# A change to a kernel

A Trainium2 kernel in raw Bass. Each change is traced through the code before it is run; then its result is given, and at the end why.

## The inputs

From the reference program:

~~~python
D_MODEL = 1024
BATCH = 1
SEQ = 256
DEPTH = 2
RMS_EPS = 1e-6
CHUNK = 128
A_HEADS = 4
A_HEAD_DIM = D_MODEL // 8
A_WIDTH = A_HEADS * A_HEAD_DIM
B_GROUP = 16
B_WIDTH = D_MODEL // 2
B_GROUPS = B_WIDTH // B_GROUP
B_STATE = 64
DT_MIN = 1e-3
DT_MAX = 1e-1
AB_IN = 2 * A_WIDTH + B_WIDTH
AB_OUT = A_WIDTH + B_WIDTH
C_HEADS = 8
QK_NOPE = 128
QK_ROPE = 64
V_HEAD = 128
Q_LORA = 384
KV_LORA = 256
C_IN = Q_LORA + KV_LORA + QK_ROPE
ROPE_THETA = 10000.0
Q_BLOCK = 128
D_FF = 2816
N_EXPERTS = 8
TOP_K = 2
D_FF_EXPERT = 3584
MOE_BLOCK = 128
kernel_name = "hybrid_sgu_s5_mla_moe_encoder"
~~~

The reference program's inputs, by name, type and shape:

~~~text
x: float32 [1, 256, 1024]
c: float32 [1, 1024]
ada_w: float32 [2, 1024, 6144]
ada_b: float32 [2, 6144]
norm_mix_g: float32 [2, 1024]
norm_ffn_g: float32 [2, 1024]
final_g: float32 [1024]
ab_w_in: float32 [1, 1024, 1536]
sgu_v_g: float32 [1, 4, 128]
sgu_w_s: float32 [1, 4, 128, 128]
sgu_b_s: float32 [1, 4, 128]
s5_lam_re: float32 [1, 2, 32, 64]
s5_lam_im: float32 [1, 2, 32, 64]
s5_log_dt: float32 [1, 2, 32]
s5_b_re: float32 [1, 2, 32, 64, 16]
s5_b_im: float32 [1, 2, 32, 64, 16]
s5_c_re: float32 [1, 2, 32, 16, 64]
s5_c_im: float32 [1, 2, 32, 16, 64]
s5_d: float32 [1, 512]
s5_w_glu: float32 [1, 512, 512]
ab_w_out: float32 [1, 1024, 1024]
ffn_w1: float32 [1, 1024, 2816]
ffn_w3: float32 [1, 1024, 2816]
ffn_w2: float32 [1, 2816, 1024]
mla_w_in: float32 [1, 1024, 704]
mla_q_norm_g: float32 [1, 384]
mla_kv_norm_g: float32 [1, 256]
mla_w_uq: float32 [1, 384, 1536]
mla_w_ukv: float32 [1, 256, 2048]
mla_w_o: float32 [1, 1024, 1024]
moe_w_router: float32 [1, 1024, 8]
moe_w1: float32 [1, 8, 1024, 3584]
moe_w3: float32 [1, 8, 1024, 3584]
moe_w2: float32 [1, 8, 3584, 1024]
~~~

## The kernel

This version passes the check below. Parts that the changes do not touch are left out, as marked.

~~~python
import concourse.bass as bass
from concourse import mybir
from contextlib import ExitStack
F32 = mybir.dt.float32
I32 = mybir.dt.int32
ALU = mybir.AluOpType
ACT = mybir.ActivationFunctionType
AX = mybir.AxisListType
P = 128
D, T = 1024, 256
KD, TT = D // P, T // P
EPS = 1e-6
HEADS_A = 4
STATE, GROUPS = 64, 32
QUADS = 4
S5_TILES = 32
BATCHES = S5_TILES // 2
F_DENSE = 2816 // P
HEADS, QT, KVT = 8, 3, 2
SCALE = (128 + 64) ** -0.5
E_N = 8
F_CHUNKS = 3584 // 512
SPILL = 3
BLOCKS = E_N + SPILL
SLOTS, ITEM = 7, 4096
TWO_PI = 6.283185307179586
ROUND = 12582912.0
ROUND12 = 3072.0
OFF = 4096.0
SIZES = ([8 * 512] * 4 + [8 * 512] * 3 + [8 * 512] * 20 + [4 * 512] + [8 * 512] * 2
# ... lines 31 to 33 left out
I_MOE = 55
MOE_ITEMS = 3 * F_CHUNKS
COLS = {}
def _cols(table, spec):
    at = 0
    for name, n in spec:
        table[name] = (at, at + n)
        at += n
    return at
N_KEEP = _cols(COLS, [("c", 8), ("ada_b", 96), ("g_mix", 16), ("g_ffn", 16), ("g_fin", 8), ("g_sgu", 4),
                      ("d_skip", 4), ("g_q", 3), ("g_kv", 2), ("half_pi", 1), ("ident", P), ("step", 8), ("down", 8)])
COLS_A = {}
N_A = _cols(COLS_A, [("b_re", 8 * P), ("b_im", 8 * P), ("c_re", S5_TILES * 32), ("c_im", S5_TILES * 32),
                     ("lam_re", 32), ("lam_im", 32), ("log_dt", 32), ("w_s", 512), ("b_s", 512), ("iota", T)])
COLS_C = {}
N_C = _cols(COLS_C, [("cos", T), ("sin", T), ("rot", P)])
COLS_D = {}
N_D = _cols(COLS_D, [("router", 64), ("iota_s", P), ("tri", P)])
def trunk(nc, x_in, keep_in, a_in, c_in, d_in, pre_in, moe_in, out, upto=4):
    ctx = ExitStack()
    with ctx:
        def sb(name, shape, dt=F32):
            return ctx.enter_context(nc.sbuf_tensor(name, shape, dt))
        def sem(name):
            return ctx.enter_context(nc.semaphore(name))
# ... lines 59 to 62 left out
        keep = sb("keep", [P, N_KEEP])
        ones = sb("ones", [P, P])
        cs = sb("cs", [P, KD])
        mod = sb("mod", [P, 96])
        gain = sb("gain", [P, 4, KD])
        var = sb("var", [P, T])
        rstd = sb("rstd", [P, T])
        ARENA = 17288
        arena = sb("arena", [P, ARENA])
        psum = ctx.enter_context(nc.psum_tensor("psum", [P, 8, 512], F32))
        bank = [psum[:, i, :] for i in range(8)]
        def kp(name):
            a, b = COLS[name]
            return keep[:, a:b]
        ident = kp("ident")
        class Phase:
            def __init__(self):
                self.at = 0
            def cut(self, *shape):
                n = 1
                for s in shape:
                    n *= s
                v = arena[:, self.at:self.at + n]
                self.at += n
                assert self.at <= ARENA, self.at
                if len(shape) == 2:
                    v = v.rearrange("p (a b) -> p a b", a=shape[0])
                if len(shape) == 3:
                    v = v.rearrange("p (a b c) -> p a b c", a=shape[0], b=shape[1])
                return v
        ph = Phase()
        pa = ph.cut(N_A)
        def ka(name):
            a, b = COLS_A[name]
            return pa[:, a:b]
        b_re = ka("b_re").rearrange("p (a b) -> p a b", a=8)
        b_im = ka("b_im").rearrange("p (a b) -> p a b", a=8)
        c_re = ka("c_re").rearrange("p (a b) -> p a b", a=32)
        c_im = ka("c_im").rearrange("p (a b) -> p a b", a=32)
        w_s = ka("w_s").rearrange("p (a b) -> p a b", a=4)
# ... lines 103 to 115 left out
        part = ph.cut(2, T)
        xre = ph.cut(2, 2, T)
        xim = ph.cut(2, 2, T)
        row = ph.cut(2, 512)
        mod_rows = [ph.cut(P), rstd[:, 0:P], rstd[:, P:2 * P]]
        ab = h
        t1, t2, zr, zi = (sq[:, 2 * i:2 * i + 2, :] for i in range(4))
        s_tmp = sq[:, 0:2, :]
        ph = Phase()
        silu_f = ph.cut(4, T)
        act_f = ph.cut(4, T)
        ph = Phase()
        pc = ph.cut(N_C)
# ... lines 129 to 144 left out
        ph = Phase()
        pd = ph.cut(N_D)
# ... lines 147 to 166 left out
        spill_int = ctx.enter_context(nc.sbuf_tensor("spill_int", [1, 8], I32))
# ... lines 168 to 170 left out
        act_own, dve_own, pool_own = sem("act_own"), sem("dve_own"), sem("pool_own")
        cs_ready, ones_ready = sem("cs_ready"), sem("ones_ready")
        sq_ready, ss_ready, var_ready, rstd_ready, xn_ready, h_act, h_dve = (
            sem(n) for n in ("sq_ready", "ss_ready", "var_ready", "rstd_ready", "xn_ready", "h_act", "h_dve"))
        row_ready, row_copied = sem("row_ready"), sem("row_copied")
        row_sent = [sem("row_sent0"), sem("row_sent1")]
        modc_ready, mod_ready = sem("modc_ready"), sem("mod_ready")
        uvb_ready, uvb_act = sem("uvb_ready"), sem("uvb_act")
        rev_ready = sem("rev_ready")
        vvar_ready, vstd_ready, v_ready = sem("vvar_ready"), sem("vstd_ready"), sem("v_ready")
# ... lines 181 to 183 left out
        vw_ready, vw_used, xs_ready, c_done, yq_ready, tab_used = (
            sem(n) for n in ("vw_ready", "vw_used", "xs_ready", "c_done", "yq_ready", "tab_used"))
# ... lines 186 to 200 left out
            sem(n) for n in ("eup", "esilu", "eact", "etr", "etr_copied", "ydone", "ye_act", "ye_dve", "sc_mm", "y_added"))
        moe_done = sem("moe_done")
        stored = sem("stored")
        modr = [sem("modrows_a"), sem("modrows_b"), sem("modrows_c")]
        block = ctx.enter_context(nc.Block())
        def ada_place(a):
            return (0, 4 * a) if a < 4 else (1, 4 * (a - 4)) if a < 12 else (2, 4 * (a - 12))
        SS_BANK = [2, 4, 0, 6, 0]
        N_NORM = {1: 1, 2: 2, 3: 3, 4: 4}[upto]
        def job_out(job):
            if job < 4:
                return qn[:, 2 * job:2 * job + 2, :]
            if job < 6:
                return qr[:, 2 * (job - 4):2 * (job - 4) + 2, :]
            if job < 10:
                return kn[:, 2 * (job - 6):2 * (job - 6) + 2, :]
            return vv[:, (job - 10) // 2, ((job - 10) % 2) * 512:((job - 10) % 2) * 512 + 512]
        def pick_at(b, i):
            flat = pick.rearrange("p a b c -> p (a b c)")
            return flat[:, bass.ds(b * (TT * P) + i * P, P)]
        def spread_at(b):
            flat = spread.rearrange("p a b -> p (a b)")
            return flat[:, bass.ds(b * T, T)]
        @block.sync
        def _(eng):
            eng.dma_start(keep[:, :], keep_in).then_inc(keep_s, 16)
            eng.dma_start(x[:, :, :], x_in).then_inc(x_in_s, 16)
            limit = [0, 30, 48, 55, 55][upto]
            for i in range(limit):
                if i >= SLOTS:
                    eng.wait_ge(items_used, i - SLOTS + 1)
                n = SIZES[i]
                eng.dma_start(ring[:, i % SLOTS, 0:n], pre_in[i, :, 0:n]).then_inc(item_in[i % SLOTS], 16)
                if i == 3:
                    eng.dma_start(pa, a_in).then_inc(pa_s, 16)
            if upto == 4:
                def expert_items(e, b):
                    for m in range(MOE_ITEMS):
                        i = I_MOE + m
                        eng.wait_ge(items_used, b * MOE_ITEMS + (i - SLOTS + 1))
                        eng.dma_start(ring[:, i % SLOTS, :], moe_in[e, m]).then_inc(item_in[i % SLOTS], 16)
                expert_items(0, 0)
                with eng.Fori(1, E_N) as b:
# ... lines 244 to 254 left out
        def _(eng):
            own = [0]
            def link(ins):
                own[0] += 1
                ins.then_inc(pool_own, 1)
                eng.wait_ge(pool_own, own[0])
            eng.wait_ge(pa_s, 16)
            eng.wait_ge(angle_ready, 1)
            for b in range(BATCHES):
                q, dr, jp = b // 4, (b // 2) % 2, b % 2
                tiles = [dr * 16 + q * 4 + 2 * jp + i for i in range(2)]
                for i, t in enumerate(tiles):
                    eng.tensor_scalar(part[:, i, :], iota_t, thi[:, t:t + 1], None, ALU.mult)
                    ins = eng.tensor_scalar(whole[:, i, :], iota_t, th[:, t:t + 1], ROUND, ALU.mult, ALU.add)
# ... lines 269 to 279 left out
            if upto >= 3:
                eng.wait_ge(x_updated, 2 * KD)
                eng.dma_start(pc, c_in).then_inc(pc_s, 16)
            if upto == 4:
                eng.wait_ge(x_updated, 3 * KD)
                eng.dma_start(pd, d_in).then_inc(pd_s, 16)
        @block.scalar
        def _(eng):
            own = [0]
            def link(ins):
                own[0] += 1
                ins.then_inc(act_own, 1)
                eng.wait_ge(act_own, own[0])
            def copy_row(a):
                eng.wait_ge(row_ready, a + 1)
                if a >= 2:
                    eng.wait_ge(row_sent[a % 2], 16 * (a // 2))
                eng.activation(row[0:1, a % 2, :], bank[a % 2][0:1, :], ACT.Copy).then_inc(row_copied, 1)
                eng.wait_ge(row_copied, a + 1)
                t, r = ada_place(a)
                eng.dma_start(mod_rows[t][r:r + 4, :], row[0:1, a % 2, :].rearrange("o (a b) -> o a b", a=4))\
                    .then_inc(row_sent[a % 2], 16)
            def norm(n, final=False):
                if n == 0:
                    eng.wait_ge(x_in_s, 16)
                else:
                    eng.wait_ge(x_updated, KD * n)
                eng.activation(sq[:, :, :], x[:, :, :], ACT.Square).then_inc(sq_ready, 1)
                if n == 0:
                    return
                norm_root(n)
                norm_apply(n, final)
            def norm_root(n):
                eng.wait_ge(var_ready, n + 1)
                eng.activation(rstd[:, :], var[:, :], ACT.Sqrt).then_inc(rstd_ready, 1)
            def norm_apply(n, final=False):
                if final:
                    return
                eng.wait_ge(xn_ready, n + 1)
                eng.wait_ge(mod_ready, 1 + (n > 0))
                sh = (n // 2) * 48 + (n % 2) * 24
                for k in range(0, KD, 2):
                    ins = eng.activation(h[:, k, :], sq[:, k, :], ACT.Identity, bias=mod[:, sh + k:sh + k + 1],
                                         scale=gain[:, n, k:k + 1])
                ins.then_inc(h_act, 1)
            eng.wait_ge(keep_s, 16)
            eng.activation(cs[:, :], kp("c"), ACT.Silu).then_inc(cs_ready, 1)
            norm(0)
            for a in range(4):
                copy_row(a)
            norm_root(0)
            eng.wait_ge(pa_s, 16)
            link(eng.activation(dt, ka("log_dt"), ACT.Exp))
            eng.wait_ge(sc1_ready, 1)
            eng.activation(mag, tmp_a, ACT.Exp).then_inc(exps_ready, 1)
            eng.wait_ge(angle_ready, 1)
            eng.activation(s1, th, ACT.Sin, scale=TWO_PI)
            link(eng.activation(tmp_b, th, ACT.Abs))
            eng.activation(c1, tmp_b, ACT.Sin, bias=kp("half_pi"), scale=-TWO_PI).then_inc(exps_ready, 1)
            norm_apply(0)
            for i in range(2):
                eng.wait_ge(uvb_ready, i + 1)
                eng.activation(ua[:, 2 * i:2 * i + 2, :], bank[2 + i][:, :].rearrange("p (a b) -> p a b", a=2),
# ... lines 343 to 346 left out
            for i in range(2):
                eng.wait_ge(uvb_ready, i + 5)
                eng.activation(ub[:, 2 * i:2 * i + 2, :], bank[6 + i][:, :].rearrange("p (a b) -> p a b", a=2),
                               ACT.Copy).then_inc(uvb_act, 1)
            eng.wait_ge(vvar_ready, 1)
            eng.activation(vstat, vstat, ACT.Sqrt).then_inc(vstd_ready, 1)
            def tables(b):
                eng.wait_ge(turn_ready, b + 1)
                if b >= 2:
                    eng.wait_ge(tab_used, b - 1)
                link(eng.activation(tab_s[:, b % 2], turn[:, b % 2], ACT.Sin, scale=TWO_PI))
                link(eng.activation(turn[:, b % 2], turn[:, b % 2], ACT.Abs))
                eng.activation(tab_c[:, b % 2], turn[:, b % 2], ACT.Sin, bias=kp("half_pi"), scale=-TWO_PI)\
                    .then_inc(tab_ready, 1)
            tables(0)
            tables(1)
            a = 4
            for b in range(BATCHES):
                for _ in range(2 if b < 4 else 1):
                    copy_row(a)
                    a += 1
                if b + 2 < BATCHES:
                    tables(b + 2)
            eng.wait_ge(yq_ready, QUADS)
# ... lines 371 to 376 left out
            if upto >= 2:
                for f in range(F_DENSE):
                    eng.wait_ge(up_ready, f + 1)
                    if f >= 4:
                        eng.wait_ge(actf_ready, f - 3)
                    eng.activation(silu_f[:, f % 4, :], bank[f % 4][:, 0:T], ACT.Silu).then_inc(silu_ready, 1)
                norm(2, upto == 2)
            if upto >= 3:
                for i in range(3):
                    eng.wait_ge(z_ready, i + 1)
                    eng.activation(z[:, 2 * i:2 * i + 2, :], bank[1 + i][:, :].rearrange("p (a b) -> p a b", a=2),
                                   ACT.Copy).then_inc(z_act, 1)
                eng.wait_ge(z_act, 3)
                eng.activation(sq[:, 0:5, :], z[:, 0:5, :], ACT.Square).then_inc(zsq_ready, 1)
                eng.wait_ge(zvar_ready, 1)
                eng.activation(rstd2, var2, ACT.Sqrt).then_inc(zstd_ready, 1)
                for job in range(0, 14, 2):
                    eng.wait_ge(qk_mm, job + 1)
                    eng.activation(job_out(job), bank[job % 4][:, :] if job >= 10 else
                                   bank[job % 4][:, :].rearrange("p (a b) -> p a b", a=2), ACT.Copy).then_inc(qk_act, 1)
                for hd in range(HEADS + 1):
                    if hd < HEADS:
# ... lines 399 to 406 left out
                    if hd >= 1:
# ... lines 408 to 411 left out
                        eng.activation(probs_t[:, g % 2], bank[2 + g % 2][:, :].rearrange("p (a b) -> p a b", a=2),
                                       ACT.Copy).then_inc(pt_ready, 1)
                norm(3, upto == 3)
            if upto == 4:
# ... lines 416 to 425 left out
                with eng.Fori(0, more + E_N) as b:
                    eng.wait_ge(hg_mm, b * 2 + 1)
                    eng.activation(hg[:, 0:4, :], bank[6][:, :].rearrange("p (a b) -> p a b", a=4), ACT.Copy).then_inc(hg_act, 1)
                    def silu(c):
                        eng.wait_ge(eup, b * F_CHUNKS + c + 1)
                        if c >= 2:
                            eng.wait_ge(eact, b * F_CHUNKS + c - 1)
                        eng.activation(silu_e[:, c % 2, :], bank[2 * (c % 2)][:, :], ACT.Silu).then_inc(esilu, 1)
                    silu(0)
                    silu(1)
                    for c in range(F_CHUNKS):
                        eng.wait_ge(etr, b * F_CHUNKS + c + 1)
                        eng.activation(act_t[:, c % 2, :], bank[6 + c % 2][:, :], ACT.Copy).then_inc(etr_copied, 1)
                        if c + 2 < F_CHUNKS:
                            silu(c + 2)
                    eng.wait_ge(ydone, b + 1)
                    eng.activation(ye[:, 0:512], bank[4][:, :], ACT.Copy).then_inc(ye_act, 1)
                norm(4, True)
        @block.vector
        def _(eng):
            own = [0]
            def link(ins):
                own[0] += 1
                ins.then_inc(dve_own, 1)
                eng.wait_ge(dve_own, own[0])
            def norm(n, final=False):
                eng.wait_ge(ss_ready, n + 1)
                link(eng.tensor_scalar(var[:, :], bank[SS_BANK[n]][:, 0:T], 1.0 / D, EPS, ALU.mult, ALU.add))
                eng.reciprocal(var[:, :], var[:, :]).then_inc(var_ready, 1)
                if n == 0:
                    return
                norm_apply(n, final)
            def norm_apply(n, final=False):
                eng.wait_ge(rstd_ready, n + 1)
                eng.tensor_tensor(sq[:, :, :], x[:, :, :], rstd[:, :].unsqueeze(1).to_broadcast([P, KD, T]), ALU.mult)\
                    .then_inc(xn_ready, 1)
                eng.wait_ge(xn_ready, n + 1)
                if final:
                    for k in range(KD):
                        ins = eng.tensor_scalar(h[:, k, :], sq[:, k, :], kp("g_fin")[:, k:k + 1], None, ALU.mult)
                else:
                    sh = (n // 2) * 48 + (n % 2) * 24
                    for k in range(1, KD, 2):
                        ins = eng.tensor_scalar(h[:, k, :], sq[:, k, :], gain[:, n, k:k + 1], mod[:, sh + k:sh + k + 1],
                                                ALU.mult, ALU.add)
                ins.then_inc(h_dve, 1)
            def make_gain(n):
                sc = (n // 2) * 48 + (n % 2) * 24 + 8
                g = kp("g_mix" if n % 2 == 0 else "g_ffn")[:, (n // 2) * 8:(n // 2) * 8 + 8]
                return eng.scalar_tensor_tensor(gain[:, n, :], mod[:, sc:sc + 8], 1.0, g, ALU.add, ALU.mult)
            def residual(count, gate_at, base_bank, ready, done):
                for m in range(KD):
                    eng.wait_ge(ready, done(m))
                    eng.scalar_tensor_tensor(x[:, m, :], bank[base_bank + m // 2][:, (m % 2) * T:(m % 2) * T + T],
                                             mod[:, gate_at + m:gate_at + m + 1], x[:, m, :], ALU.mult, ALU.add)\
                        .then_inc(x_updated, 1)
            eng.memset(ones[:, :], 1.0).then_inc(ones_ready, 1)
            eng.wait_ge(keep_s, 16)
            norm(0)
            eng.wait_ge(pa_s, 16)
            eng.wait_ge(act_own, 1)
            eng.tensor_tensor(tmp_a, ka("lam_re"), dt, ALU.mult).then_inc(sc1_ready, 1)
            link(eng.tensor_tensor(th, ka("lam_im"), dt, ALU.mult))
            link(eng.tensor_scalar(th, th, 1.0 / TWO_PI, None, ALU.mult))
            link(eng.tensor_scalar(tlo, th, ROUND, ROUND, ALU.add, ALU.subtract))
            link(eng.tensor_tensor(th, th, tlo, ALU.subtract))
            link(eng.tensor_scalar(thi, th, ROUND12, ROUND12, ALU.add, ALU.subtract))
            eng.tensor_tensor(tlo, th, thi, ALU.subtract).then_inc(angle_ready, 1)
            eng.wait_ge(modc_ready, 1)
            link(eng.tensor_tensor(mod[:, 0:16], bank[3][:, 0:16], kp("ada_b")[:, 0:16], ALU.add))
            link(make_gain(0))
            eng.sem_inc(mod_ready, 1)
            norm_apply(0)
            eng.wait_ge(exps_ready, 2)
            link(eng.tensor_tensor(s1, s1, mag, ALU.mult))
            link(eng.tensor_tensor(c1, c1, mag, ALU.mult))
# ... lines 502 to 537 left out
            eng.wait_ge(vstd_ready, 1)
            eng.tensor_tensor(v8, v8, vstat.unsqueeze(2).to_broadcast([P, 8, P]), ALU.mult).then_inc(v_ready, 1)
            def gating():
                for g in range(HEADS_A):
                    eng.wait_ge(s_ready, g // 2 + 1)
                    src = bank[6 + g // 2][:, (g % 2) * T:(g % 2) * T + T].rearrange("p (a b) -> p a b", a=TT)
                    dst = s_tmp[:, g % 2, :].rearrange("p (a b) -> p a b", a=TT)
                    link(eng.scalar_tensor_tensor(dst, src, kp("g_sgu")[:, g:g + 1],
                                                  b_s[:, g, :].unsqueeze(1).to_broadcast([P, TT, P]), ALU.mult, ALU.add))
                    ins = eng.tensor_tensor(ab[:, g, :], ua[:, g, :], s_tmp[:, g % 2, :], ALU.mult)
                    link(ins)
                eng.sem_inc(s_used, 1)
            gating()
            def combine(q):
                eng.wait_ge(c_done, 4 * (q + 1))
                yb = bank[6 + q % 2]
                link(eng.scalar_tensor_tensor(ab[:, 4 + q, :], ub[:, q, :], kp("d_skip")[:, q:q + 1], yb[:, 0:T],
                                              ALU.mult, ALU.add))
                eng.tensor_tensor(ab[:, 4 + q, :], ab[:, 4 + q, :], yb[:, T:2 * T][:, ::-1], ALU.add).then_inc(yq_ready, 1)
                eng.wait_ge(yq_ready, q + 1)
            for b in range(BATCHES):
# ... lines 559 to 563 left out
                s, c = tab_s[:, b % 2], tab_c[:, b % 2]
                eng.wait_ge(vw_ready, b + 1)
                eng.wait_ge(tab_ready, b + 1)
                eng.tensor_tensor(zr, v_ps, c, ALU.mult)
# ... lines 568 to 585 left out
                eng.wait_ge(tab_used, b + 1)
                eng.tensor_tensor(xim[:, b % 2], t1, t2, ALU.add).then_inc(xs_ready, 1)
                eng.wait_ge(xs_ready, b + 1)
                if b % 4 == 0 and b:
                    combine(b // 4 - 1)
            combine(QUADS - 1)
            eng.wait_ge(modc_ready, 3)
            eng.tensor_tensor(mod[:, 16:48], bank[0][:, 0:32], kp("ada_b")[:, 16:48], ALU.add)
            link(eng.tensor_tensor(mod[:, 48:96], bank[1][:, 0:48], kp("ada_b")[:, 48:96], ALU.add))
            make_gain(1)
            make_gain(2)
            link(make_gain(3))
# ... lines 598 to 670 left out
                def best(src, m, first):
                    link(eng.tensor_reduce(top[:, m, :], src, AX.X, ALU.max))
                    link(eng.tensor_tensor(is1, src, top[:, m, :].unsqueeze(2).to_broadcast(b3), ALU.is_equal))
                    link(eng.tensor_tensor(key, is1, down, ALU.mult))
                    link(eng.tensor_reduce(top[:, m + 1, :], key, AX.X, ALU.max))
                    link(eng.tensor_tensor(first, key, top[:, m + 1, :].unsqueeze(2).to_broadcast(b3), ALU.is_equal))
# ... lines 677 to 747 left out
        def _(eng):
            def item(i, k):
                eng.wait_ge(item_in[i % SLOTS], 16 * (i // SLOTS + 1))
                n = SIZES[i]
                return ring[:, i % SLOTS, 0:n].rearrange("p (k n) -> p k n", k=k)
            def norm_sum(n):
                eng.wait_ge(sq_ready, n + 1)
                for k in range(KD):
                    ins = eng.matmul(bank[SS_BANK[n]][:, 0:T], ones[:, :], sq[:, k, :], start=k == 0, stop=k == KD - 1)
                ins.then_inc(ss_ready, 1)
            def ada(a):
                i = a if a < 4 else I_ADA2 + a - 4
                w = item(i, KD)
                if a >= 2:
                    eng.wait_ge(row_copied, a - 1)
                for k in range(KD):
                    ins = eng.matmul(bank[a % 2][0:1, :], cs[:, k:k + 1], w[:, k, :], start=k == 0, stop=k == KD - 1)
                ins.then_inc(row_ready, 1)
                eng.wait_ge(row_ready, a + 1)
                eng.sem_inc(items_used, 1)
            def h_ready(n):
                eng.wait_ge(h_act, n + 1)
                eng.wait_ge(h_dve, n + 1)
            eng.wait_ge(ones_ready, 1)
            norm_sum(0)
            eng.wait_ge(cs_ready, 1)
            for a in range(4):
                ada(a)
            eng.wait_ge(row_sent[0], 32)
            eng.wait_ge(row_sent[1], 32)
            eng.transpose(bank[3][:, 0:16], mod_rows[0][0:16, :], ident[0:16, 0:16]).then_inc(modc_ready, 1)
            h_ready(0)
            def tiles4(i, base, ready):
                w = item(i, KD)
                for m in range(4):
                    for k in range(KD):
                        ins = eng.matmul(bank[base + m // 2][:, (m % 2) * T:(m % 2) * T + T], w[:, k, m * P:(m + 1) * P],
                                         h[:, k, :], start=k == 0, stop=k == KD - 1)
                    if m == 3:
                        ins.then_inc(items_used, 1)
                        eng.wait_ge(items_used, i + 1)
                        eng.sem_inc(ready, 1)
                    elif m == 1:
                        ins.then_inc(ready, 1)
            eng.wait_ge(mod_ready, 1)
            tiles4(I_U, 2, uvb_ready)
            w = item(I_V, KD)
# ... lines 795 to 801 left out
            def b_products(b):
                q, dr, jp = b // 4, (b // 2) % 2, b % 2
                if b == 0:
                    eng.wait_ge(uvb_act, 6)
                elif b >= 2:
                    eng.wait_ge(vw_used, b - 1)
                if dr:
                    eng.wait_ge(rev_ready, 1)
                src = ub_rev if dr else ub
                for o, mat in ((0, b_re), (T, b_im)):
                    for i in range(2):
                        r = 32 * (2 * jp + i)
                        ins = eng.matmul(bank[2 + 2 * (b % 2) + i][:, o:o + T], mat[r:r + 32, dr * 4 + q, :],
                                         src[r:r + 32, q, :], start=True, stop=True)
                ins.then_inc(vw_ready, 1)
            def c_products(b):
                q, dr, jp = b // 4, (b // 2) % 2, b % 2
                eng.wait_ge(xs_ready, b + 1)
                if q >= 2 and b % 4 == 0:
                    eng.wait_ge(yq_ready, q - 1)
                for i in range(2):
                    r, t = 32 * (2 * jp + i), dr * 16 + q * 4 + 2 * jp + i
                    o = bank[6 + q % 2][r:r + 32, dr * T:(dr + 1) * T]
                    eng.matmul(o, c_re[:, t, :], xre[:, b % 2, i, :], start=True, stop=False, tile_position=(0, r))
                    ins = eng.matmul(o, c_im[:, t, :], xim[:, b % 2, i, :], start=False, stop=True, tile_position=(0, r))
                ins.then_inc(c_done, 1)
            b_products(0)
            b_products(1)
            a = 4
            for b in range(BATCHES):
                for _ in range(2 if b < 4 else 1):
                    ada(a)
                    a += 1
                    if a == 5:
                        eng.wait_ge(v_ready, 1)
                        for g in range(HEADS_A):
                            for i in range(TT):
# ... lines 839 to 845 left out
                c_products(b)
                if b + 2 < BATCHES:
                    b_products(b + 2)
            eng.wait_ge(row_copied, 24)
            for s in row_sent:
                eng.wait_ge(s, 16 * 12)
            eng.transpose(bank[0][:, 0:32], mod_rows[1][0:32, :], ident[0:32, 0:32]).then_inc(modc_ready, 1)
            eng.transpose(bank[1][:, 0:48], mod_rows[2][0:48, :], ident[0:48, 0:48]).then_inc(modc_ready, 1)
            eng.wait_ge(gelu_ready, 1)
            w = item(I_GLU, 4)
            for m in range(4):
# ... lines 857 to 862 left out
            eng.sem_inc(items_used, 1)
            def project(first, src, base, count):
                for i in range(2):
                    w = item(first + i, KD)
                    for m in range(4):
                        t = 4 * i + m
                        for k in range(KD):
                            ins = eng.matmul(bank[base + t // 2][:, (t % 2) * T:(t % 2) * T + T], w[:, k, m * P:(m + 1) * P],
                                             src[:, k, :], start=k == 0, stop=k == KD - 1)
                        if t % 2:
                            ins.then_inc(proj_ready, 2)
                    eng.wait_ge(proj_ready, count + 4 * i + 4)
                    eng.sem_inc(items_used, 1)
# ... lines 876 to 937 left out
                def job_begin(job):
                    if job >= 4:
                        if job % 2 == 0:
                            eng.wait_ge(qk_act, job // 2 - 1)
                        else:
                            eng.wait_ge(qk_dve, job // 2 - 1)
                def two_tiles(job, w, kt, src0, col):
                    job_begin(job)
                    for i in range(2):
                        for k in range(kt):
                            ins = eng.matmul(bank[job % 4][:, i * T:(i + 1) * T], w[:, k, col + i * P:col + (i + 1) * P],
                                             z[:, src0 + k, :], start=k == 0, stop=k == kt - 1)
                    ins.then_inc(qk_mm, 1)
# ... lines 951 to 976 left out
                def scores(hd):
                    if hd >= 2:
                        eng.wait_ge(exp_ready, hd - 1)
                    r = 64 * (hd % 2)
                    for i in range(TT):
                        o = bank[hd % 2][:, i * T:(i + 1) * T]
                        eng.matmul(o, qn[:, hd, i * P:(i + 1) * P], kn[:, hd, :], start=True, stop=False)
                        ins = eng.matmul(o, qr[r:r + 64, hd // 2, i * P:(i + 1) * P], k_rope[r:r + 64, :], start=False, stop=True)
                    ins.then_inc(score_ready, 1)
                def turn_probs(hd):
                    eng.wait_ge(probs_ready, hd + 1)
                    if hd >= 2:
                        eng.wait_ge(pt_ready, hd - 1)
                    for kt in range(TT):
                        for i in range(TT):
                            ins = eng.transpose(bank[2 + hd % 2][:, kt * T + i * P:kt * T + (i + 1) * P],
                                                probs[:, hd % 2, i, kt * P:(kt + 1) * P], ident)
                    ins.then_inc(pt_mm, 1)
                def values(hd):
                    eng.wait_ge(pt_ready, hd + 1)
                    if hd >= 2:
                        eng.wait_ge(o_ready, hd - 1)
                    for kt in range(TT):
                        ins = eng.matmul(bank[4 + hd % 2][:, 0:T], vv[:, kt, hd * P:(hd + 1) * P], probs_t[:, hd % 2, kt, :],
                                         start=kt == 0, stop=kt == TT - 1)
                    ins.then_inc(o_mm, 1)
# ... lines 1003 to 1045 left out
                    def e_item(m, k):
                        i = I_MOE + m
                        eng.wait_ge(item_in[i % SLOTS], b * (16 * MOE_ITEMS // SLOTS) + 16 * (i // SLOTS + 1))
                        return ring[:, i % SLOTS, :].rearrange("p (k n) -> p k n", k=k)
# ... lines 1050 to 1072 left out
                    def e_turn(c):
                        eng.wait_ge(eact, b * F_CHUNKS + c + 1)
                        if c >= 1:
                            eng.wait_ge(etr_copied, b * F_CHUNKS + c)
                        for f in range(4):
                            ins = eng.transpose(bank[6 + c % 2][:, f * P:(f + 1) * P], act_e[:, c % 2, f * P:(f + 1) * P], ident)
                        ins.then_inc(etr, 1)
# ... lines 1080 to 1112 left out
UP_ITEM, DOWN_ITEM, MOE_ORDER = [0] * F_CHUNKS, [0] * F_CHUNKS, []
# ... lines 1114 to 1122 left out
def layout(inp):
# ... lines 1124 to 1126 left out
    def col(v):
        return np.asarray(v, f).reshape(-1, P).T
    def tiles(w, n):
        k = w.shape[0] // P
        return w.reshape(k, P, w.shape[1]).transpose(1, 0, 2).reshape(P, -1)
    out = {}
    out["x"] = np.ascontiguousarray(a["x"][0].T.reshape(KD, P, T).transpose(1, 0, 2))
    keep = np.zeros((P, N_KEEP), f)
    def put(dst, table, name, v):
        s, e = table[name]
        dst[:, s:e] = v
# ... lines 1138 to 1149 left out
    put(keep, COLS, "down", np.arange(E_N, 0, -1, dtype=f)[None, :])
    out["keep"] = keep
    pa = np.zeros((P, N_A), f)
    for name, src in (("b_re", a["s5_b_re"][0]), ("b_im", a["s5_b_im"][0])):
        m = np.zeros((4, 2, 16, 2, 4, 2, STATE), f)
        s = src.reshape(2, 4, 4, 2, STATE, 16)
        for g in range(2):
            m[:, g, :, :, :, g, :] = s[:, :, :, g].transpose(2, 4, 0, 1, 3)
        put(pa, COLS_A, name, m.reshape(P, -1))
    for name, src in (("c_re", a["s5_c_re"][0]), ("c_im", a["s5_c_im"][0])):
        m = np.zeros((2, STATE, S5_TILES, 2, 16), f)
        s = src.reshape(S5_TILES, 2, 16, STATE)
# ... lines 1162 to 1171 left out
    pc = np.zeros((P, N_C), f)
    inv = 10000.0 ** (-np.arange(0, 64, 2, dtype=f) / f(64))
    ang = np.arange(T, dtype=f)[None, :] * inv.astype(f)[:, None]
    put(pc, COLS_C, "cos", np.tile(np.cos(ang), (4, 1)))
    put(pc, COLS_C, "sin", np.tile(np.concatenate([-np.sin(ang), np.sin(ang)]), (2, 1)))
# ... lines 1177 to 1181 left out
    pd = np.zeros((P, N_D), f)
# ... lines 1183 to 1186 left out
    pre = np.zeros((I_MOE, P, ITEM), f)
    def item(i, w):
        pre[i, :, 0:w.shape[1]] = w
# ... lines 1190 to 1200 left out
        cut = slice(j * 512, min((j + 1) * 512, F_DENSE * P))
# ... lines 1202 to 1214 left out
    moe = np.zeros((E_N, MOE_ITEMS, P, ITEM), f)
# ... lines 1216 to 1223 left out
def program(nc, shapes, upto=4):
    args = [nc.dram_tensor(f"in_{n}", s, F32, kind="ExternalInput").ap() for n, s in shapes.items()]
    out = nc.dram_tensor("out_0", (P, KD, T), F32, kind="ExternalOutput").ap()
    trunk(nc, *args, out, upto=upto)
def kernel(**inputs):
    import numpy as np
    import concourse.bacc as bacc
    from concourse.bass_utils import run_bass_kernel_spmd
    arrays = layout(inputs)
    nc = bacc.Bacc("TRN2", target_bir_lowering=False, num_devices=1)
    program(nc, {n: arrays[n].shape for n in ("x", "keep", "pa", "pc", "pd", "pre", "moe")})
    r = run_bass_kernel_spmd(nc, [{f"in_{n}": v for n, v in arrays.items()}], core_ids=[0])
    y = np.asarray(r.results[0]["out_0"])
    return np.ascontiguousarray(y.transpose(1, 0, 2).reshape(D, T).T).reshape(1, T, D)
~~~

## The check

Each version is built for the chip and then run in the instruction-level simulator with its race detector on. The run must end, and the outputs must be finite and agree with the reference within bounds. A version can fail by a data race, a semaphore race, a deadlock, NaN or inf, wrong values, a read of memory that it has not written, or a refusal by the build. The simulator fills memory that was never written with NaN and refuses most reads of bytes that still belong to an earlier tile. The race detector takes semaphore waits and drains, with what follows from them, as order. Queue order serves between TensorE's matmuls and transposes, except in the row-tile case below; on another engine it does not order a compute instruction's write after an earlier compute instruction's read, whatever the distance. It also counts as data races, when nothing orders them, two engines on one PSUM bank and 32-partition quadrant, reads included; two matmuls from different row tiles of one tiling mode into one bank and quadrant; and two Pool instructions in which different Q7 cores both read or both write the same 16 partitions, the cores being counted from each operand's start partition. A wait on an engine's compute instruction covers its earlier compute instructions. Most reads of SBUF or PSUM bytes last written under another tensor's name are refused, padding included.

## Change 1, to the kernel above

~~~diff
--- before.py
+++ after.py
@@ -43,13 +43,13 @@
 N_KEEP = _cols(COLS, [("c", 8), ("ada_b", 96), ("g_mix", 16), ("g_ffn", 16), ("g_fin", 8), ("g_sgu", 4),
                       ("d_skip", 4), ("g_q", 3), ("g_kv", 2), ("half_pi", 1), ("ident", P), ("step", 8), ("down", 8)])
 COLS_A = {}
-N_A = _cols(COLS_A, [("b_re", 8 * P), ("b_im", 8 * P), ("c_re", S5_TILES * 32), ("c_im", S5_TILES * 32),
+N_A = _cols(COLS_A, [("c_re", S5_TILES * 32), ("c_im", S5_TILES * 32),
                      ("lam_re", 32), ("lam_im", 32), ("log_dt", 32), ("w_s", 512), ("b_s", 512), ("iota", T)])
 COLS_C = {}
 N_C = _cols(COLS_C, [("cos", T), ("sin", T), ("rot", P)])
 COLS_D = {}
 N_D = _cols(COLS_D, [("router", 64), ("iota_s", P), ("tri", P)])
-def trunk(nc, x_in, keep_in, a_in, c_in, d_in, pre_in, moe_in, out, upto=4):
+def trunk(nc, x_in, keep_in, a_in, b_in, c_in, d_in, pre_in, moe_in, out, upto=4):
     ctx = ExitStack()
     with ctx:
         def sb(name, shape, dt=F32):
@@ -63,11 +63,12 @@
         keep = sb("keep", [P, N_KEEP])
         ones = sb("ones", [P, P])
         cs = sb("cs", [P, KD])
+        cs_rows = sb("cs_rows", [P, KD, 32])
         mod = sb("mod", [P, 96])
         gain = sb("gain", [P, 4, KD])
         var = sb("var", [P, T])
         rstd = sb("rstd", [P, T])
-        ARENA = 17288
+        ARENA = 17040
         arena = sb("arena", [P, ARENA])
         psum = ctx.enter_context(nc.psum_tensor("psum", [P, 8, 512], F32))
         bank = [psum[:, i, :] for i in range(8)]
@@ -95,8 +96,6 @@
         def ka(name):
             a, b = COLS_A[name]
             return pa[:, a:b]
-        b_re = ka("b_re").rearrange("p (a b) -> p a b", a=8)
-        b_im = ka("b_im").rearrange("p (a b) -> p a b", a=8)
         c_re = ka("c_re").rearrange("p (a b) -> p a b", a=32)
         c_im = ka("c_im").rearrange("p (a b) -> p a b", a=32)
         w_s = ka("w_s").rearrange("p (a b) -> p a b", a=4)
@@ -116,8 +115,8 @@
         part = ph.cut(2, T)
         xre = ph.cut(2, 2, T)
         xim = ph.cut(2, 2, T)
-        row = ph.cut(2, 512)
-        mod_rows = [ph.cut(P), rstd[:, 0:P], rstd[:, P:2 * P]]
+        row = ph.cut(2, P)
+        b_mat = ph.cut(2, 8, P)
         ab = h
         t1, t2, zr, zi = (sq[:, 2 * i:2 * i + 2, :] for i in range(4))
         s_tmp = sq[:, 0:2, :]
@@ -173,8 +172,8 @@
         sq_ready, ss_ready, var_ready, rstd_ready, xn_ready, h_act, h_dve = (
             sem(n) for n in ("sq_ready", "ss_ready", "var_ready", "rstd_ready", "xn_ready", "h_act", "h_dve"))
         row_ready, row_copied = sem("row_ready"), sem("row_copied")
-        row_sent = [sem("row_sent0"), sem("row_sent1")]
-        modc_ready, mod_ready = sem("modc_ready"), sem("mod_ready")
+        col_ready, col_used, mod_ready = sem("col_ready"), sem("col_used"), sem("mod_ready")
+        b_loaded = [sem("b_loaded0"), sem("b_loaded1")]
         uvb_ready, uvb_act = sem("uvb_ready"), sem("uvb_act")
         rev_ready = sem("rev_ready")
         vvar_ready, vstd_ready, v_ready = sem("vvar_ready"), sem("vstd_ready"), sem("v_ready")
@@ -201,10 +200,8 @@
             sem(n) for n in ("eup", "esilu", "eact", "etr", "etr_copied", "ydone", "ye_act", "ye_dve", "sc_mm", "y_added"))
         moe_done = sem("moe_done")
         stored = sem("stored")
-        modr = [sem("modrows_a"), sem("modrows_b"), sem("modrows_c")]
         block = ctx.enter_context(nc.Block())
-        def ada_place(a):
-            return (0, 4 * a) if a < 4 else (1, 4 * (a - 4)) if a < 12 else (2, 4 * (a - 12))
+        ADA_OF = [(4 + 2 * b, 2) if b < 4 else (8 + b, 1) for b in range(BATCHES)]
         SS_BANK = [2, 4, 0, 6, 0]
         N_NORM = {1: 1, 2: 2, 3: 3, 4: 4}[upto]
         def job_out(job):
@@ -258,10 +255,16 @@
                 own[0] += 1
                 ins.then_inc(pool_own, 1)
                 eng.wait_ge(pool_own, own[0])
+            eng.dma_start(b_mat[:, 0], b_in[0]).then_inc(b_loaded[0], 16)
             eng.wait_ge(pa_s, 16)
             eng.wait_ge(angle_ready, 1)
             for b in range(BATCHES):
                 q, dr, jp = b // 4, (b // 2) % 2, b % 2
+                n = b // 2 + 1
+                if b % 2 == 0 and n < BATCHES // 2:
+                    if n >= 2:
+                        eng.wait_ge(vw_ready, 2 * (n - 1))
+                    eng.dma_start(b_mat[:, n % 2], b_in[n]).then_inc(b_loaded[n % 2], 16)
                 tiles = [dr * 16 + q * 4 + 2 * jp + i for i in range(2)]
                 for i, t in enumerate(tiles):
                     eng.tensor_scalar(part[:, i, :], iota_t, thi[:, t:t + 1], None, ALU.mult)
@@ -293,12 +296,8 @@
             def copy_row(a):
                 eng.wait_ge(row_ready, a + 1)
                 if a >= 2:
-                    eng.wait_ge(row_sent[a % 2], 16 * (a // 2))
-                eng.activation(row[0:1, a % 2, :], bank[a % 2][0:1, :], ACT.Copy).then_inc(row_copied, 1)
-                eng.wait_ge(row_copied, a + 1)
-                t, r = ada_place(a)
-                eng.dma_start(mod_rows[t][r:r + 4, :], row[0:1, a % 2, :].rearrange("o (a b) -> o a b", a=4))\
-                    .then_inc(row_sent[a % 2], 16)
+                    eng.wait_ge(col_ready, a - 1)
+                eng.activation(row[:, a % 2, :], bank[a % 2][:, 0:P], ACT.Copy).then_inc(row_copied, 1)
             def norm(n, final=False):
                 if n == 0:
                     eng.wait_ge(x_in_s, 16)
@@ -323,11 +322,13 @@
                                          scale=gain[:, n, k:k + 1])
                 ins.then_inc(h_act, 1)
             eng.wait_ge(keep_s, 16)
-            eng.activation(cs[:, :], kp("c"), ACT.Silu).then_inc(cs_ready, 1)
+            link(eng.activation(cs[:, :], kp("c"), ACT.Silu))
+            eng.activation(cs_rows[:, :, :], cs[:, :].unsqueeze(2).to_broadcast([P, KD, 32]), ACT.Copy).then_inc(cs_ready, 1)
             norm(0)
             for a in range(4):
                 copy_row(a)
             norm_root(0)
+            norm_apply(0)
             eng.wait_ge(pa_s, 16)
             link(eng.activation(dt, ka("log_dt"), ACT.Exp))
             eng.wait_ge(sc1_ready, 1)
@@ -336,7 +337,6 @@
             eng.activation(s1, th, ACT.Sin, scale=TWO_PI)
             link(eng.activation(tmp_b, th, ACT.Abs))
             eng.activation(c1, tmp_b, ACT.Sin, bias=kp("half_pi"), scale=-TWO_PI).then_inc(exps_ready, 1)
-            norm_apply(0)
             for i in range(2):
                 eng.wait_ge(uvb_ready, i + 1)
                 eng.activation(ua[:, 2 * i:2 * i + 2, :], bank[2 + i][:, :].rearrange("p (a b) -> p a b", a=2),
@@ -360,11 +360,9 @@
                     .then_inc(tab_ready, 1)
             tables(0)
             tables(1)
-            a = 4
             for b in range(BATCHES):
-                for _ in range(2 if b < 4 else 1):
-                    copy_row(a)
-                    a += 1
+                for i in range(ADA_OF[b][1]):
+                    copy_row(ADA_OF[b][0] + i)
                 if b + 2 < BATCHES:
                     tables(b + 2)
             eng.wait_ge(yq_ready, QUADS)
@@ -479,11 +477,21 @@
                     eng.scalar_tensor_tensor(x[:, m, :], bank[base_bank + m // 2][:, (m % 2) * T:(m % 2) * T + T],
                                              mod[:, gate_at + m:gate_at + m + 1], x[:, m, :], ALU.mult, ALU.add)\
                         .then_inc(x_updated, 1)
+            def take_columns(a):
+                eng.wait_ge(col_ready, a + 1)
+                eng.tensor_tensor(mod[:, 4 * a:4 * a + 4], bank[a % 2][:, P:2 * P:32], kp("ada_b")[:, 4 * a:4 * a + 4],
+                                  ALU.add).then_inc(col_used, 1)
+                eng.wait_ge(col_used, a + 1)
             eng.memset(ones[:, :], 1.0).then_inc(ones_ready, 1)
             eng.wait_ge(keep_s, 16)
             norm(0)
+            for a in range(4):
+                take_columns(a)
+            link(make_gain(0))
+            eng.sem_inc(mod_ready, 1)
+            norm_apply(0)
             eng.wait_ge(pa_s, 16)
-            eng.wait_ge(act_own, 1)
+            eng.wait_ge(act_own, 2)
             eng.tensor_tensor(tmp_a, ka("lam_re"), dt, ALU.mult).then_inc(sc1_ready, 1)
             link(eng.tensor_tensor(th, ka("lam_im"), dt, ALU.mult))
             link(eng.tensor_scalar(th, th, 1.0 / TWO_PI, None, ALU.mult))
@@ -491,11 +499,6 @@
             link(eng.tensor_tensor(th, th, tlo, ALU.subtract))
             link(eng.tensor_scalar(thi, th, ROUND12, ROUND12, ALU.add, ALU.subtract))
             eng.tensor_tensor(tlo, th, thi, ALU.subtract).then_inc(angle_ready, 1)
-            eng.wait_ge(modc_ready, 1)
-            link(eng.tensor_tensor(mod[:, 0:16], bank[3][:, 0:16], kp("ada_b")[:, 0:16], ALU.add))
-            link(make_gain(0))
-            eng.sem_inc(mod_ready, 1)
-            norm_apply(0)
             eng.wait_ge(exps_ready, 2)
             link(eng.tensor_tensor(s1, s1, mag, ALU.mult))
             link(eng.tensor_tensor(c1, c1, mag, ALU.mult))
@@ -588,10 +591,10 @@
                 eng.wait_ge(xs_ready, b + 1)
                 if b % 4 == 0 and b:
                     combine(b // 4 - 1)
+                for i in range(ADA_OF[b][1]):
+                    take_columns(ADA_OF[b][0] + i - 1)
             combine(QUADS - 1)
-            eng.wait_ge(modc_ready, 3)
-            eng.tensor_tensor(mod[:, 16:48], bank[0][:, 0:32], kp("ada_b")[:, 16:48], ALU.add)
-            link(eng.tensor_tensor(mod[:, 48:96], bank[1][:, 0:48], kp("ada_b")[:, 48:96], ALU.add))
+            take_columns(23)
             make_gain(1)
             make_gain(2)
             link(make_gain(3))
@@ -759,12 +762,17 @@
                 i = a if a < 4 else I_ADA2 + a - 4
                 w = item(i, KD)
                 if a >= 2:
-                    eng.wait_ge(row_copied, a - 1)
+                    eng.wait_ge(col_used, a - 1)
                 for k in range(KD):
-                    ins = eng.matmul(bank[a % 2][0:1, :], cs[:, k:k + 1], w[:, k, :], start=k == 0, stop=k == KD - 1)
+                    for j in range(4):
+                        ins = eng.matmul(bank[a % 2][32 * j:32 * j + 32, 0:P], cs_rows[:, k, :], w[:, k, j * P:(j + 1) * P],
+                                         start=k == 0, stop=k == KD - 1, tile_position=(0, 32 * j))
                 ins.then_inc(row_ready, 1)
                 eng.wait_ge(row_ready, a + 1)
                 eng.sem_inc(items_used, 1)
+            def ada_turn(a):
+                eng.wait_ge(row_copied, a + 1)
+                eng.transpose(bank[a % 2][:, P:2 * P], row[:, a % 2, :], ident).then_inc(col_ready, 1)
             def h_ready(n):
                 eng.wait_ge(h_act, n + 1)
                 eng.wait_ge(h_dve, n + 1)
@@ -773,9 +781,9 @@
             eng.wait_ge(cs_ready, 1)
             for a in range(4):
                 ada(a)
-            eng.wait_ge(row_sent[0], 32)
-            eng.wait_ge(row_sent[1], 32)
-            eng.transpose(bank[3][:, 0:16], mod_rows[0][0:16, :], ident[0:16, 0:16]).then_inc(modc_ready, 1)
+                if a:
+                    ada_turn(a - 1)
+            ada_turn(3)
             h_ready(0)
             def tiles4(i, base, ready):
                 w = item(i, KD)
@@ -805,34 +813,37 @@
                     eng.wait_ge(uvb_act, 6)
                 elif b >= 2:
                     eng.wait_ge(vw_used, b - 1)
+                n = b // 2
+                if jp == 0:
+                    eng.wait_ge(b_loaded[n % 2], 16 * (n // 2 + 1))
                 if dr:
                     eng.wait_ge(rev_ready, 1)
                 src = ub_rev if dr else ub
-                for o, mat in ((0, b_re), (T, b_im)):
-                    for i in range(2):
-                        r = 32 * (2 * jp + i)
-                        ins = eng.matmul(bank[2 + 2 * (b % 2) + i][:, o:o + T], mat[r:r + 32, dr * 4 + q, :],
-                                         src[r:r + 32, q, :], start=True, stop=True)
+                for i in range(2):
+                    for o in range(2):
+                        ins = eng.matmul(bank[2 + 2 * (b % 2) + i][:, o * T:(o + 1) * T],
+                                         b_mat[:, n % 2, 2 * (2 * jp + i) + o, :], src[:, q, :], start=True, stop=True)
                 ins.then_inc(vw_ready, 1)
             def c_products(b):
                 q, dr, jp = b // 4, (b // 2) % 2, b % 2
                 eng.wait_ge(xs_ready, b + 1)
                 if q >= 2 and b % 4 == 0:
                     eng.wait_ge(yq_ready, q - 1)
-                for i in range(2):
-                    r, t = 32 * (2 * jp + i), dr * 16 + q * 4 + 2 * jp + i
-                    o = bank[6 + q % 2][r:r + 32, dr * T:(dr + 1) * T]
-                    eng.matmul(o, c_re[:, t, :], xre[:, b % 2, i, :], start=True, stop=False, tile_position=(0, r))
-                    ins = eng.matmul(o, c_im[:, t, :], xim[:, b % 2, i, :], start=False, stop=True, tile_position=(0, r))
+                for mat, xs in ((c_re, xre), (c_im, xim)):
+                    for i in range(2):
+                        r, t = 32 * (2 * jp + i), dr * 16 + q * 4 + 2 * jp + i
+                        ins = eng.matmul(bank[6 + q % 2][r:r + 32, dr * T:(dr + 1) * T], mat[:, t, :], xs[:, b % 2, i, :],
+                                         start=xs is xre, stop=xs is xim, tile_position=(0, r))
                 ins.then_inc(c_done, 1)
             b_products(0)
             b_products(1)
-            a = 4
             for b in range(BATCHES):
-                for _ in range(2 if b < 4 else 1):
+                for i in range(ADA_OF[b][1]):
+                    a = ADA_OF[b][0] + i
                     ada(a)
-                    a += 1
-                    if a == 5:
+                    if a > 4:
+                        ada_turn(a - 1)
+                    if a == 4:
                         eng.wait_ge(v_ready, 1)
                         for g in range(HEADS_A):
                             for i in range(TT):
@@ -846,11 +857,7 @@
                 c_products(b)
                 if b + 2 < BATCHES:
                     b_products(b + 2)
-            eng.wait_ge(row_copied, 24)
-            for s in row_sent:
-                eng.wait_ge(s, 16 * 12)
-            eng.transpose(bank[0][:, 0:32], mod_rows[1][0:32, :], ident[0:32, 0:32]).then_inc(modc_ready, 1)
-            eng.transpose(bank[1][:, 0:48], mod_rows[2][0:48, :], ident[0:48, 0:48]).then_inc(modc_ready, 1)
+            ada_turn(23)
             eng.wait_ge(gelu_ready, 1)
             w = item(I_GLU, 4)
             for m in range(4):
@@ -1150,12 +1157,13 @@
     put(keep, COLS, "down", np.arange(E_N, 0, -1, dtype=f)[None, :])
     out["keep"] = keep
     pa = np.zeros((P, N_A), f)
-    for name, src in (("b_re", a["s5_b_re"][0]), ("b_im", a["s5_b_im"][0])):
-        m = np.zeros((4, 2, 16, 2, 4, 2, STATE), f)
+    m = np.zeros((4, 2, 4, 2, 16, 4, 2, 2, STATE), f)
+    for n, src in enumerate((a["s5_b_re"][0], a["s5_b_im"][0])):
         s = src.reshape(2, 4, 4, 2, STATE, 16)
-        for g in range(2):
-            m[:, g, :, :, :, g, :] = s[:, :, :, g].transpose(2, 4, 0, 1, 3)
-        put(pa, COLS_A, name, m.reshape(P, -1))
+        for pr in range(4):
+            for g in range(2):
+                m[:, :, pr, g, :, pr, n, g, :] = s[:, :, pr, g].transpose(1, 0, 3, 2)
+    out["pb"] = m.reshape(8, P, 8, P)
     for name, src in (("c_re", a["s5_c_re"][0]), ("c_im", a["s5_c_im"][0])):
         m = np.zeros((2, STATE, S5_TILES, 2, 16), f)
         s = src.reshape(S5_TILES, 2, 16, STATE)
@@ -1231,7 +1239,7 @@
     from concourse.bass_utils import run_bass_kernel_spmd
     arrays = layout(inputs)
     nc = bacc.Bacc("TRN2", target_bir_lowering=False, num_devices=1)
-    program(nc, {n: arrays[n].shape for n in ("x", "keep", "pa", "pc", "pd", "pre", "moe")})
+    program(nc, {n: arrays[n].shape for n in ("x", "keep", "pa", "pb", "pc", "pd", "pre", "moe")})
     r = run_bass_kernel_spmd(nc, [{f"in_{n}": v for n, v in arrays.items()}], core_ids=[0])
     y = np.asarray(r.results[0]["out_0"])
     return np.ascontiguousarray(y.transpose(1, 0, 2).reshape(D, T).T).reshape(1, T, D)
~~~

### Trace

1. Hunks in order.
- COLS_A loses b_re and b_im; `trunk` gains `b_in`.
- New `cs_rows` [P, 8, 32]; ARENA goes from 17288 to 17040.
- `row` becomes [2, P], `mod_rows` goes, `b_mat` [2, 8, P] comes.
- Semaphores: row_sent, modc_ready and modr go; col_ready, col_used and b_loaded[2] come. `ADA_OF` replaces ada_place.
- Pool: loads b_mat from DRAM.
- ScalarE: copy_row copies 128 partitions without a DMA; cs_rows is built; norm_apply(0) moves earlier.
- VectorE: take_columns reads banks 0/1 into mod; act_own wait becomes 2; the order moves.
- TensorE: ada in four column tiles, ada_turn, b_products with K=128, c_products reordered.
- Host: `pb` array of shape (8, P, 8, P).

2. Arguments. `program` passes x, keep, pa, pb, pc, pd, pre, moe; `trunk` takes x_in, keep_in, a_in, b_in, c_in, d_in, pre_in, moe_in. They match in order.

3. Space. Phase A loses 2048 + 1152 words and gains 256 + 2048, so its end drops by 896 words. The other phases' cuts are partly left out, so their fit under 17040 cannot be formed. Per partition, cs_rows adds 1024 bytes and the arena sheds 248 × 4 = 992, a net growth of 32 bytes. A printed and inferred sum is ring 114688, arena 68160, keep 302 × 4 = 1208, ones 512, cs 32, cs_rows 1024, mod 384, gain 128, var and rstd 2048: 188184. With x, h and sq at 8192 each, if all are separate tensors, it is 212760, and spill_int adds 32 for 212792. The Trainium skill gives about 208 KiB, 212992 bytes. Lines 59 to 62 are left out, but the printed lines show no overflow.

4. Does `pb` hold the right blocks? m has axes (q, dr, pr, g, 16, pr, n, g, 64). The target slice is (4, 2, 16, 64), and `s[:, :, pr, g].transpose(1, 0, 3, 2)` turns (dr, q, 64, 16) into (q, dr, 16, 64). The block index is 2q + dr, equal to `b // 2` for b = 4q + 2dr + jp. Column block 2·pr + n equals `2 * (2 * jp + i) + o`. Rows of other pairs are zero, so K=128 with `src[:, q, :]` gives the old product.

5. Is b_mat's double buffer ordered? Pool loads block 0 into slot 0, and at b=0 block 1 into slot 1. At b=2, n=2 waits `vw_ready` ≥ 2, which follows products 0 and 1, the readers of slot 0. At b=12, n=7 waits 12, products 0 to 11, so block 5 in slot 1 is done. At b=14, n=8 is skipped. TensorE waits 16, 16, 32, 32, and so on per slot; each reload follows the earlier wait through vw_ready, so only one load per semaphore is in flight. For deadlock: at even b Pool needs b_products(b−1), issued after c_products(b−3), which needs at most turn b−2. That is already delivered.

6. Arena reuse: silu_f and act_f now cover c_re and c_im at words 0 to 2047. ScalarE writes silu_f only after up_ready, a TensorE increment issued after every c_products. Closed by `eng.wait_ge(up_ready, f + 1)`.

7. ada's groups. For each k, four matmuls write quadrants j = 0..3 of one bank, cols 0:P, interleaved. The Trainium skill says the start flag clears bits per bank and quadrant, and that groups in different quadrants are independent. They are column tiles, so no row-tile clash arises. The output [32, 128] per j leaves all 128 partitions written, so copy_row reads written bytes. The transpose puts partition 32j into column P + 32j; `P:2 * P:32` picks four columns, matching mod[:, 4a:4a+4].

8. First phase, by hand. ada(0); ada(1), turn(0); ada(2) waits col_used 1 (take 0), turn(1); ada(3) waits col_used 2, turn(2); turn(3). ScalarE copy_row(3) waits col_ready 2, which frees row slot 1. VectorE takes 0, 1, 2, 3, leaving col_used at 4. Then make_gain(0), mod_ready, norm_apply(0), which waits for rstd_ready from norm_root(0), issued by ScalarE after its four copies. No cycle. `wait_ge(act_own, 2)` is right: the Silu link is 1, the Exp link on dt is 2.

9. Main loop indices. `ADA_OF[0]` is (4, 2), so TensorE runs ada(4), ada(5), ada_turn(4). VectorE at b=0 runs `take_columns(ADA_OF[b][0] + i - 1)` for i = 0, 1: columns 3 and 4. Was column 3 not already taken? The opening `for a in range(4): take_columns(a)` took 0, 1, 2 and 3. So take_columns(3) runs twice. At b=1 it takes 5, 6; at b=4, with (12, 1), 11; at b=15, 22; then 23. Only 3 repeats, and col_used ends at 25 rather than 24.

10. What does the repeat read? `bank[1][:, P:2 * P:32]`, on VectorE, after `col_ready` ≥ 4, long met. Which TensorE access to bank 1 is near? ada(5) writes bank 1 cols 0:P in all quadrants, waiting, besides its ring item, only `col_used` ≥ 4. The first four takes already gave 4, so nothing makes ada(5) follow the repeat.

11. Could ada(5) be ordered before the repeat instead? VectorE reaches it after xs_ready of batch 0. Its printed waits are vw_ready 1 (b_products(0), before ada(4)), tab_ready and tab_used, with gating's s_ready from the matmuls placed after ada(4) and before ada(5). Left-out lines 559 to 563 and 568 to 585 could hold further waits, but the TensorE signals past ada(5) that ScalarE awaits, row_ready 6, come in copy_row(5), after tables(1); tab_ready 1 precedes that. No printed line links the two. A VectorE read and a TensorE write share bank 1 and its quadrants unordered.

12. Consequence for the following take. The count runs one ahead: ada(6) waits `col_used` ≥ 5, which the repeated take(3) already supplies. take(4) reads bank 0 after col_ready 5, while ada(6) writes bank 0. c_products(0) waits only xs_ready 1, before both takes. So this pair is unordered as well, and the same slip carries through the later a. take_columns' own wait also passes one early.

13. Values. ada writes cols 0:P while takes read P:2P, and the repeat would write the same sum into mod[:, 12:16], provided bank 1's columns still hold turn(3). turn(5) comes after ada(6), which needs the repeat's increment, so those columns stand. The numbers would likely be right; ordering is what breaks.

14. Remaining. c_products interleaves two groups in different quadrants with tile_position (0, r); start in each clears only its own quadrant. The dr=1 start comes after dr=0 has finished. copy_row(a) overwriting row slot a % 2 follows turn(a − 2) by `col_ready` ≥ a − 1. Both close.

15. Forecast. The repeated take_columns(3) at b=0 meets no TensorE order against ada(5) on bank 1, and the surplus col_used lets ada(6) run beside take(4) on bank 0. Both are PSUM bank conflicts that hold by the wait structure on every schedule. No earlier refusal follows from the printed lines, so a data race is expected.

Verdict before the run: it fails with a data race (chance of passing: 5 in 100).

### Result

The version failed with a data race.

~~~text
PsumBankConflict: PSUM bank conflict (core 0): DVE READ(psum) and the earlier PE WRITE(psum) both use PSUM bank 1, partitions 0-31, and nothing orders them: the earlier instruction is PE instruction #297 and engine DVE is only synchronized with PE instructions through #268.
Prior Instruction I-2946 :  PE Matmult out=[dt.float32@psum_set+512:[[4096, 32], [1, 128]]] in=[dt.float32@ring_set+7680:[[28672, 128], [1, 128]], dt.float32@cs_rows_set+224:[[256, 128], [1, 32]]] start_tensor_calc=False stop_tensor_calc=True tile_size=(128, 32) tile_position=(0, 0) 
Current Instruction I-1534 : DVE TensorTensor wait:S[col_ready]>=4 out=[dt.float32@mod_set+12:[[96, 128], [1, 4]]] in=[dt.float32@psum_set+640:[[4096, 128], [32, 4]], dt.float32@keep_set+20:[[302, 128], [1, 4]]] op=AluOpType.add  update:S[col_used]++1
~~~

## Trying a fix

Step 9 found the repeated take, step 10 its race: the DVE read waiting `col_ready` ≥ 4 into mod+12 is take_columns(3) again, the PE write to bank 1 is in ada(5). A repair must skip column 3 in the batch loop, which also cures step 12's surplus count.

~~~diff
--- before.py
+++ after.py
@@ -593,5 +593,6 @@
                     combine(b // 4 - 1)
                 for i in range(ADA_OF[b][1]):
-                    take_columns(ADA_OF[b][0] + i - 1)
+                    if ADA_OF[b][0] + i > 4:
+                        take_columns(ADA_OF[b][0] + i - 1)
             combine(QUADS - 1)
             take_columns(23)
~~~

Batch 0 now takes only column 4, so every column is taken once and col_used ends at 24. ada(a) then waits for exactly take a − 2, the last reader of its bank. ada(7) waits for take 5, which follows VectorE's batch 1; its products and tables are already issued, so no cycle appears. No space changes. The risk is a second fault in the left-out arena cuts or bank users that the first race hid. Chance of passing: 85 in 100.

The patched version passed the check.

The run confirms that dropping the one repeated take removes the reported conflict and that no other fault appears; the patched version was not run on a chip. The patch cures the fault. It adds no wait and takes back no part of the change: the condition is settled when the kernel is built and drops only column 3 at b = 0. The forecast's doubt about left-out lines did not come true in the simulator.

## Why change 1 failed

The rule is the check's: two engines on one PSUM bank and 32-partition quadrant need an order, reads included; the Trainium skill's page "PSUM — Partial Sum Buffer" agrees. Before the change `eng.wait_ge(row_copied, a - 1)` put each ada after the copy of its bank, and VectorE read banks 0 and 1 only after `modc_ready` ≥ 3. A chip can be harmed: that page reports a collision error and wrong read data when such accesses overlap; whether these two overlap in time is not run.

The trace in hindsight. Steps 9, 10 and 12 decided it.

Step 13's "the repeat would write the same sum" assumes an undisturbed read; the same page says that colliding reads mostly return wrong data.

Step 11 rested partly on left-out lines; the message settles that doubt, since nothing orders the pair. The patched version shows that the build accepts the space of step 3 and, in simulation, the `pb` values of step 4 and the b_mat reload of step 5. Step 12's second pair, ada(6) against take(4), is not in the message; in the patched version the wait for 5 orders it.

To carry over. When a per-item handshake counts with one semaphore and its loop is split into a prologue and a lagged main loop, list the indices each part handles at the seam: a repeated item touches its buffer after the count has already released the next writer, and its extra increment lets every later wait on that count pass one early.
